# A change to a kernel

A Trainium2 kernel in Tile. Each change is traced through the code before it is run; then its result is given, and at the end why.

## The inputs

From the reference program:

~~~python
D_MODEL = 1024
BATCH = 1
SEQ = 128
DEPTH = 1
DEC_BATCH = 1
DEC_SEQ = 512
PAST_LEN = 256
GRID_W = 64
ML_HEADS = 4
ML_HEAD_DIM = D_MODEL // ML_HEADS
ML_WIDTH = ML_HEADS * ML_HEAD_DIM
DA_HEADS = 8
DA_HEAD_DIM = D_MODEL // (2 * DA_HEADS)
DA_V_DIM = 2 * DA_HEAD_DIM
DA_QK_WIDTH = 2 * DA_HEADS * DA_HEAD_DIM
DA_WIDTH = DA_HEADS * DA_V_DIM
D_FF = 2816
N_MOD = 9
N_GATE_COLS = 4 * ML_HEADS
CHUNK = 128
Q_BLOCK = 128
ROPE_BASE = 10000.0
EPS = 1e-6
IN_SIZES = (ML_WIDTH, ML_WIDTH, ML_WIDTH, ML_WIDTH, N_GATE_COLS,
            DA_QK_WIDTH, DA_QK_WIDTH, DA_WIDTH, D_MODEL, D_MODEL)
D_IN = 4 * ML_WIDTH + N_GATE_COLS + 2 * DA_QK_WIDTH + DA_WIDTH + 2 * D_MODEL
kernel_name = 'diffusion_hybrid_mlstm_diffattn_step'
~~~

The reference program's inputs, by name, type and shape:

~~~text
x_prompt: float32 [1, 128, 1024]
x_sample: float32 [1, 512, 1024]
c: float32 [1, 1024]
cache_k: float32 [1, 1, 256, 8, 2, 64]
cache_v: float32 [1, 1, 256, 8, 128]
state_C: float32 [1, 1, 2, 4, 256, 256]
state_n: float32 [1, 1, 2, 4, 256]
state_m: float32 [1, 1, 2, 4]
c_ctx: float32 [1024]
w_ada: float32 [1, 1024, 9216]
b_ada: float32 [1, 9216]
g_norm: float32 [1, 3, 1024]
ffn1_w1: float32 [1, 1024, 2816]
ffn1_w3: float32 [1, 1024, 2816]
ffn1_w2: float32 [1, 2816, 1024]
ffn2_w1: float32 [1, 1024, 2816]
ffn2_w3: float32 [1, 1024, 2816]
ffn2_w2: float32 [1, 2816, 1024]
w_in: float32 [1, 1024, 9232]
b_gate: float32 [1, 16]
g_qn: float32 [1, 64]
g_kn: float32 [1, 64]
lam_q1: float32 [1, 64]
lam_k1: float32 [1, 64]
lam_q2: float32 [1, 64]
lam_k2: float32 [1, 64]
g_sub: float32 [1, 128]
g_mh: float32 [1, 4, 256]
w_br_m: float32 [1, 1024, 1024]
w_br_d: float32 [1, 1024, 1024]
w_out: float32 [1, 1024, 1024]
~~~

## The kernel

This version passes the check below. Parts that the changes do not touch are left out, as marked.

~~~python
from contextlib import ExitStack, contextmanager
import concourse.bass as bass
import concourse.tile as tile
from concourse import mybir
from concourse._compat import with_exitstack
F32 = mybir.dt.float32
F32R = mybir.dt.float32r
BF16 = mybir.dt.bfloat16
AF = mybir.ActivationFunctionType
ALU = mybir.AluOpType
AX = mybir.AxisListType
PSUM = bass.MemoryType.PSUM
DRAM = bass.MemoryType.DRAM
D = 1024
# ... lines 15 to 19 left out
KT = D // 128
# ... lines 21 to 26 left out
def tile_trunk(ctx: ExitStack, tc: tile.TileContext, a: dict):
# ... lines 28 to 68 left out
    rawp = ctx.enter_context(tc.tile_pool(name="raw", bufs=2))
# ... lines 70 to 78 left out
    def load(pool, shape, src, **kw):
        t = pool.tile(shape, F32, **kw)
        dma(t, src)
# ... lines 82 to 110 left out
    def load_raw(src):
        return load(rawp, [128, 2048], src, tag="raw", name="raw")
    def split_into(h, lo, src, raw=None):
        raw = load_raw(src) if raw is None else raw
# ... lines 115 to 117 left out
    def split_w(src, pool=None, tag="w", raw=None):
        p = pool or wp
        h = p.tile([128, 2048], F32R, tag=tag + "H", name="wH")
        lo = p.tile([128, 2048], F32R, tag=tag + "L", name="wL")
        return split_into(h, lo, src, raw)
    def mm3(ps, lh, ll, rh, rl, first, last):
        mm(ps, lh, rh, start=first, stop=False)
        mm(ps, lh, rl, start=False, stop=False)
        mm(ps, ll, rh, start=False, stop=last)
# ... lines 127 to 129 left out
        def tile(self, shape, dtype, tag, name):
            i = self.order.pop(0)
            self.order.append(i)
            return self.pool.tile(shape, dtype, tag=f"b{i}", name=name)
# ... lines 134 to 137 left out
    def rstd_of(pool, ss, inv_n, shape, tag, bufs=1, ytag=None, ybufs=1):
# ... lines 139 to 146 left out
    class Stats:
# ... lines 148 to 151 left out
        def add(self, d):
# ... lines 153 to 160 left out
            if self.n < KT:
                self.at_vec = tt(vec, self.acc, self.acc, sq, ALU.add)
            else:
                self.end = sq
        def rstd(self, psum):
            ps = psum.tile([128, 512], F32, tag="mm", name="ps_ss")
            mm(ps[:, :HALF], ones, self.acc, start=True, stop=False)
            mm(ps[:, :HALF], ones, self.end, start=False, stop=True)
            return rstd_of(self.tmp, ps[:, :HALF], 1.0 / D, [128, HALF], "nr", ytag=("nry", "nsq")[self.hf], ybufs=1 + self.hf)
# ... lines 170 to 179 left out
    A11, S1, S2, A12, S3, A22, S4, A21 = range(8)
    Q = {(0, 0): A11, (1, 0): A12, (0, 1): A21, (1, 1): A22}
# ... lines 182 to 190 left out
        return psum.tile([128, 512], F32, tag="mm", name="ps_f")[:, :HALF]
    class Granule:
        def __init__(self, nk, fetch):
            self.nk, self.fetch = nk, fetch
        def load(self):
            self.raw = rawp.tile([128, 2048], F32, tag="raw", name="raw")[:, : 512 * self.nk].rearrange("p (k n) -> p k n", n=256)
            self.loaded = self.fetch(self.raw)
# ... lines 198 to 200 left out
        def parts(self, fp):
# ... lines 202 to 213 left out
            for i, t, o in [(A11, B, 0), (A12, B, nk * 128), (S4, C, 0)]:
                self.w[i] = [[w[:, o + 128 * k : o + 128 * k + 128] for k in range(nk)] for w in t]
        def sums(self):
# ... lines 217 to 221 left out
            for i, o in ((S1, 0), (S3, 128), (A22, 256 * nk), (S2, 256 * nk + 128)):
# ... lines 223 to 245 left out
    class Winograd:
        begun = None
        def operand_sums(self, pair):
            SS = {i: self.fp.tile([128, 2, 4, HALF], F32R, tag=f"s{i}", name="S") for i in (S1, S2, S3)}
            SS[S4] = self.place_of_fourth()
            self.ops = {A11: self.part[0, 0], A12: self.part[1, 0], A22: self.part[1, 1], **SS}
            a = [[[pair(2 * kh + r)[:, :, half(hf)] for hf in range(2)] for kh in range(2)] for r in range(2)]
            places = {
                S1: ((1, 1), (0, 1), (1, 1), ALU.add), S3: ((0, 1), (0, 0), (0, 1), ALU.subtract),
                S2: ((0, 0), (1, 1), (0, 0), ALU.subtract), S4: ((1, 0), (1, 0), (0, 0), ALU.subtract),
# ... lines 256 to 272 left out
            for f, i, r in (
                (terms, S1, 0), (terms, S1, 1), (terms, S3, 0), (low, S1, 0), (terms, S2, 0), (low, S1, 1), (terms, S3, 1),
                (terms, S2, 1), (low, S2, 0), (low, S2, 1),
# ... lines 276 to 283 left out
            return of((low, S3, 0), (low, S3, 1)), of((terms, S4, 0), (terms, S4, 1), (low, S4, 0), (low, S4, 1))
# ... lines 285 to 290 left out
        def copy_of(self, p, tag, bufs=1):
# ... lines 292 to 294 left out
        def products(self, work, between, then=(), ahead=None, prepared=False, narrow=0):
# ... lines 296 to 306 left out
            for i, (gr, A, done, used) in enumerate(work):
# ... lines 308 to 323 left out
                if i < narrow:
                    mm(Y, gr.w[A11][0][0], A(A11)[:, 0, 0], start=True, stop=True)
                into(X, A11, True)
                act(Y, X, AF.Copy)
                into(Z, S1, True)
# ... lines 329 to 336 left out
                into(Y, S2, False)
# ... lines 338 to 340 left out
                into(X, A12, False)
                done(0, 0, X, None)
                between(i, 1)
                into(Y, S3, False)
                u3 = copy_of(Y, "nry")
                if last:
                    done(1, 1, p5, u3)
                    into(Z, S4, False)
                    done(1, 0, Z, u2)
                    into(Y, A22, False)
# ... lines 351 to 353 left out
                def last4(into=into, done=done, Y=Y):
                    into(Y, A22, False)
                    done(0, 1, Y, None)
                def last3(into=into, done=done, Z=Z, u2=u2):
                    into(Z, S4, False)
# ... lines 359 to 364 left out
    class HalfStep(Winograd):
        def __init__(self, n, fp, tmp, psum, w1, w3, w2, summed):
# ... lines 367 to 371 left out
            self.up = [
                Granule(4, lambda raw, src=src: dma(raw, src)) for b in range(1, FB) for src in (w1[b], w3[b])
# ... lines 374 to 409 left out
        def gated_sums(self, SO):
            tt(vec, SO[:, S1], SO[:, A21], SO[:, A22], ALU.add)
            tt(vec, SO[:, S3], SO[:, A11], SO[:, A21], ALU.subtract)
            tt(vec, SO[:, S2], SO[:, S1], SO[:, A11], ALU.subtract)
            tt(vec, SO[:, S4], SO[:, A12], SO[:, S2], ALU.subtract)
        def up_done(self, b):
            box = {}
            def of_w1(f, hf, p, u):
                box[f, hf] = s = self.silu_tile(f, hf)
                if u is not None:
                    self.at_vec = tt(vec, s, p, u, ALU.add)
                    p = s
                act(s, p, AF.Silu)
            def of_w3(f, hf, p, u):
# ... lines 424 to 428 left out
                self.at_vec = tt(vec, box["SO"][:, self.Q[f, hf]], p, box.pop((f, hf)), ALU.mult)
# ... lines 430 to 444 left out
        def run_first(self, x, gate, final, between, ahead, freed):
            work, up = self.work, self.ops
            down = {q: [Whole(b1 - b0, self.fetch_w2(b0, b1, j)) for j in range(4)] for q, (b0, b1) in enumerate(FIRST_GROUPS) if q != 1}
            at = [
                [up[i] for i in (A11, S1, S2, A12)],
                [up[i] for i in (S3, S4, A22, A11, S1, S2, A12)],
                [up[S3], None, None, up[S1]],
            ]
            def fetch(q, i, eng=nc.gpsimd):
                b0, b1 = FIRST_GROUPS[q]
                return eng.dma_start(out=at[q][i][:, :, : b1 - b0].bitcast(F32), in_=self.g_dram[i, :, :, b0:b1, :])
            def moving(q, moves):
                return lambda i: fetch(q, moves[i]) if i in moves else None
            second = down[0][1].load
            down[0][1].load = lambda: None
            def used_last(i):
                if i in (A11, S1, S2, A12):
                    ins = fetch(0, (A11, S1, S2, A12).index(i), nc.sync)
                    if i == A12:
# ... lines 464 to 468 left out
            def unit(q, j, f, hf):
# ... lines 470 to 479 left out
                else:
                    self.at_vec = add_residual(x, p, 2 * j + f, hf, gate)
            def seven(j):
                def done(f, hf, p, u):
                    if u is not None:
                        p = self.add(p, u)
                    self.at_vec = add_residual(x, p, 2 * j + f, hf, gate)
                b0, b1 = FIRST_GROUPS[1]
                def used(i):
                    if j == 3 and i in (A11, S3):
                        fetch(2, {A11: 0, S3: 3}[i])
                    elif (j, i) == (3, S2):
# ... lines 492 to 495 left out
            for j in range(4):
                loaded = (down[0][j + 2] if j < 2 else mid[j - 2]).load()
                with tc.issue_after(loaded):
# ... lines 499 to 501 left out
                    for i in ((), (), (A11, S1), (S2,))[j]:
                        fetch(1, i, nc.sync)
# ... lines 504 to 510 left out
                for hf in range(2):
# ... lines 512 to 514 left out
                    if (j, hf) == (3, 0):
                        fetch(1, A12, nc.sync)
                        fetch(1, S3, nc.sync)
            def between_seven(i, hf):
                if (i, hf) == (0, 1):
                    with tc.issue_after(self.copied.ins):
                        fetch(1, A22, nc.scalar)
                        fetch(1, S4, nc.scalar)
                if (i, hf) == (3, 0):
                    for q, tag in ((1, "gA"), (2, "SO")):
                        at[2][q] = self.fp.tile([128, 2, 3, HALF], F32R, tag=tag, name="op")
                        with tc.issue_after(down[2][1].loaded):
                            fetch(2, q, nc.sync)
                between(len(work) + 4 + i, hf)
            self.products(work7, between_seven, down[2][:2], prepared=True)
            for j in range(4):
                if j < 2:
                    down[2][j + 2].load()
                if j < 3:
                    with tc.issue_after(self.at_vec.ins):
                        down[2][j + 1].split(self.fp if j < 2 else None)
                for hf in range(1 if j else 2):
                    between(len(work) + 8 + j, hf)
                    for f in range(2):
                        unit(2, j, f, hf)
                        final(2 * j + f, hf)
            for j in range(1, 4):
                for f in range(2):
                    unit(2, j, f, 1)
                    final(2 * j + f, 1)
        def run(self, x, gate, final, ahead, aside, add_pair):
            def nothing(*args):
                pass
            n = GROUPS[0][0]
            down = [Whole(n, self.fetch_w2(0, n, j)) for j in range(4)]
            up = self.ops
            at = [[up[i] for i in (A11, S1, S2, A12)], [up[i] for i in (S3, S4, A22)], None]
            def fetch(q, i, eng=nc.sync):
                b0, b1 = ((0, n), *GROUPS)[q]
                return eng.dma_start(out=at[q][i][:, :, : b1 - b0].bitcast(F32), in_=self.g_dram[i, :, :, b0:b1, :])
            work = self.up_work()
            second = down[1].load
            down[1].load = lambda: None
            def used_last(i):
                if i in (A11, S1, S2, A12):
                    ins = fetch(0, (A11, S1, S2, A12).index(i))
                    if i == A12:
                        with tc.issue_after(ins.ins):
                            second()
            work[-1][3] = used_last
            def between(i, at):
                if (i, at) == (0, 1):
                    with tc.issue_after(work[1][0].split_at):
                        aside(i, at)
                else:
                    aside(i, at)
            self.products(work, between, down[:2], ahead)
            x = x()
            def down_done(q, j):
                def done(f, hf, p, u):
                    d = 2 * j + f
                    if u is not None:
                        p = self.add(p, u)
                    add_residual(x, p, d, hf, gate)
                    if q == 2:
                        final(d, hf)
                def used(i):
                    if q == 1 and j == 3 and i in moves:
                        fetch(2, moves[i], nc.gpsimd)
                return done, used
            last = [
                [Granule(b1 - b0, self.fetch_w2(b0, b1, j)), lambda i, q=q: at[q][i], *down_done(q, j)]
                for q, (b0, b1) in zip((1, 2), GROUPS) for j in range(4)
            ]
            moves = {A11: S2, S1: A12, S2: S3, A12: A22, S3: S4}
            for j in range(4):
                ahead = down[j + 2] if j < 2 else last[j - 2][0]
                loaded = ahead.load()
                with tc.issue_after(loaded):
                    if j == 0:
                        for f in self.stores:
                            f()
                        at[1] += [self.fp.tile([128, 2, 4, HALF], F32R, tag=tag, name="op") for tag in ("gA", "SO")] + [at[0][0], at[0][3]]
                        at[2] = at[0][1:3] + at[1][:5]
                    for i in ((), (A11, S1), (S2, A12), (S3,))[j]:
                        fetch(1, i)
                if j < 3:
                    down[j + 1].split()
                else:
                    last[0][0].parts(self.fp)
                    last[0][0].sums()
                for hf in range(2):
                    for f in range(2):
                        p = acc_tile(self.psum)
                        for kh in range(2):
                            op = at[0][PLAIN_Q[kh, hf]]
                            for b in range(n):
                                w = [down[j].w(i, n * kh + b, f) for i in range(2)]
                                mm3(p, *w, op[:, 0, b], op[:, 1, b], kh + b == 0, kh == 1 and b == n - 1)
                        self.begun = begin_sum(x, p, 2 * j + f, hf, gate)
                    if j == 3:
                        fetch(1, (A22, S4)[hf], nc.gpsimd)
            def load_last(load=last[3][0].load):
                with tc.issue_after(load()):
                    for i in (A11, S1):
                        fetch(2, i)
            last[3][0].load = load_last
            def between_last(i, at):
                if (i, at) in ((0, 1), (1, 0), (2, 0), (3, 0)):
                    add_pair((2, 3, 0, 1)[i])
            self.products(last, between_last, prepared=True)
    csil_dram = dp.tile([2, D], F32, name="csil_dram")
    class Two(list):
        def __getitem__(self, idx):
            return list.__getitem__(self, idx[1])
    class Columns:
        def __init__(self, n):
            self.todo, self.then, self.next, self.left = list(range(n)), {}, [], [8] * (n // 8)
        def place(self, n, csil, load, ahead=2):
            self.n, self.csil, self.load, self.ahead = n, csil, load, ahead
            self.fetch()
        def fetch(self):
            while len(self.next) < min(self.ahead, self.n):
                gi, i = divmod(self.todo[len(self.next)], 2)
                self.next.append(self.load(a["w_ada_c"][gi, :, i]))
        def tile(self, behind=None):
            self.n -= 1
            n, (raw, junk) = self.todo.pop(0), self.next.pop(0)
            ct = 16 + n
            with ExitStack() as st:
                if behind is not None:
                    st.enter_context(tc.issue_after(behind.ins))
                for v in range(2):
                    placed(vec.tensor_tensor_reduce(
                        out=junk, in0=raw, in1=self.csil[:, v, :], op0=ALU.mult, op1=ALU.add, scale=1.0, scalar=0.0,
                        accum_out=mod[:, ct, v : v + 1],
                    ))
            self.fetch()
            m = n // 8
            self.left[m] -= 1
            if self.left[m] == 0:
                j = slice(16 + 8 * m, 24 + 8 * m)
                tt(vec, mod[:, j, :], mod[:, j, :], b_ada[:, j, None].to_broadcast([128, 8, 2]), ALU.add)
                if m in self.then:
                    self.then[m]()
    x_dram = dp.tile([128, KT, T], F32, name="x_dram")
    hh2 = []
    stats = []
    with ExitStack() as ph:
        fp = ph.enter_context(tc.tile_pool(name="ffn1", bufs=1))
        psum = Banks(ph.enter_context(tc.tile_pool(name="ps1", bufs=1, space=PSUM)))
        small = fp.tile([128, 768], F32, tag="gA", name="small")
        cpad = small[:, 0:256].rearrange("p (k n) -> p k n", k=KT)
        mrow = [small[:, 256 * (i + 1) : 256 * (i + 2)] for i in range(2)]
        vec.memset(cpad, 0.0)
        silu_table()
        act(cpad[:, :, 0:2], cT, AF.Silu)
        natural_log_exp()
        hs = HalfStep(1, fp, ntmp, psum, a["w1a"], a["w3a"], a["w2a"], range(*FIRST_GROUPS[1]))
        class Opening:
            def __init__(self):
                self.raw, self.row, self.rs, self.ss, self.sq = ({} for _ in range(5))
                self.x = [x_all[:, d, :] for d in range(KT)]
            def load(self, k):
                self.raw[k] = load(fp, [128, 2048], a["w_ada_k"][k], tag=("s1", "s2", "s4", "SO")[k % 4], name="raw_a")
            def bank(self, i, name):
                order, psum.order = psum.order, [i]
                t = psum.tile([128, 512], F32, tag="mm", name=name)
# ... lines 683 to 709 left out
            def rstd(self, hf):
# ... lines 711 to 713 left out
                ts(v, self.ss[hf], 1.0 / D, ALU.mult, EPS, ALU.add)
# ... lines 715 to 725 left out
                ps = psum.tile([128, 512], F32, tag="mm", name="ps_a")
# ... lines 727 to 737 left out
            def columns(self, k):
                row = self.row.pop(k)
                ps = psum.tile([128, 512], F32, tag="mm", name="ps_at")
# ... lines 741 to 745 left out
            def norm(self, hf, d):
# ... lines 747 to 755 left out
                self.at_vec = tt(vec, lo, self.x[d][:, half(hf)], h.bitcast(F32), ALU.subtract)
        W = [[wp.tile([128, 2048], F32R, tag="w" + t, name="wH") for t in "HL"] for _ in range(2)]
        raws = [rawp.tile([128, 2048], F32, tag="raw", name="raw") for _ in range(2)]
        PIECES = ((0, 2), (2, 4), (4, 6), (6, 8))
        def load_weights(i):
            k0, k1 = PIECES[i]
            for raw, src in zip(raws, (a["w1a"][0], a["w3a"][0])):
                dma(raw[:, 256 * k0 : 256 * k1], src[:, k0:k1])
# ... lines 764 to 804 left out
        start.columns(0)
# ... lines 806 to 817 left out
        for k in range(KT):
            def ahead(k=k):
                if k + 1 < KT:
                    start.columns(k + 1)
# ... lines 822 to 852 left out
        whole = [Whole(4, gr.fetch) for gr in hs.up[:2]]
# ... lines 854 to 860 left out
            if k + 2 < KT:
                if k in (1, 3):
                    start.divide(1, (k + 3) // 2)
                start.norm(1, k + 2)
            step(second, k, 1)
            if k == 5:
                whole[0].split(t=[((0, 2048, w1[0]),), ((0, 2048, w1[1]),)])
                hs.up[2].load()
                silu_table()
                for f in range(2):
                    hs.gate_plain(f, 0, (first[f, 0], first[f, 1]))
        end, at_act = start.at_vec, hs.at_act
        as_written[0] = False
        for f in range(2):
            hs.gate_plain(f, 1, (second[f, 0], second[f, 1]))
        def whole_units(w, gate, order):
            for f, hf in order:
                p = acc_tile(psum)
                for k in range(KT):
                    mm3(p, w.w(0, k, f), w.w(1, k, f), *hs.hh(k, hf), k == 0, k == KT - 1)
                gate(f, hf, p, None)
        whole_units(whole[0], gated[0], ((0, 1), (1, 1), (0, 0), (1, 0)))
        with tc.issue_after(end.ins), tc.issue_after(at_act.ins):
            third, fourth = hs.operand_sums(lambda r: x_all[:, 2 * r : 2 * r + 2, :])
        whole[1].split()
        hs.up[3].load()
        hs.store_g(hs.SO, 0)
        whole_units(whole[1], gated[1], ((0, 0), (1, 0), (0, 1), (1, 1)))
        with tc.issue_after(end.ins), tc.issue_after(at_act.ins):
            hs.work[0][0].parts(fp)
            hs.work[0][0].sums()
        columns = Columns(56)
        columns.then = {
            0: lambda: ts(half_m[:, 0], m_of(2), 0.5, ALU.mult), 2: lambda: scale_of(1, 4), 5: lambda: scale_of(2, 7),
            6: lambda: ts(half_m[:, 1], m_of(8), 0.5, ALU.mult),
        }
        def load_columns(src):
            raw = ada_p[0].tile([128, D], F32, tag="raw", name="raw_a", bufs=2)
            nc.gpsimd.dma_start(out=raw, in_=src)
            return raw, ada_p[1]
        ada = ExitStack()
        ada_p = []
        def begin_columns():
            with tc.issue_after(hs.work[1][0].split_at):
                fourth()
            x_stack.close()
            pool = ada.enter_context(tc.tile_pool(name="ada", bufs=1, side="right", reuse_waits="tile"))
            csil = pool.tile([128, 2, D], F32, name="csil")
            dma(csil, a["c_rows"].partition_broadcast(128))
            act(csil, csil, AF.Silu)
            nc.sync.dma_start(out=csil_dram, in_=csil[0:1])
            ada_p.extend((pool, pool.tile([128, D], BF16, name="junk")))
            columns.place(11, csil, load_columns)
        box = {}
        places = []
        def add_pair(g):
            ps = slice(2 * g, 2 * g + 2)
            nc.gpsimd.dma_start(out=box["x"][1][:, ps, :], in_=a["x"][:, ps, :], accum_op=ALU.add)
        def adds(i, at):
            if (i, at) in ((24, 1), (25, 0), (26, 0), (27, 0)):
                add_pair({24: 2, 25: 3, 26: 0, 27: 1}[i])
        def freed():
                t = hp.tile([128, 2, 2, 4, HALF], F32, tag="hL", name="ada").rearrange("p a b c n -> p (a b c n)")
                raws[:] = [t[:, :D], t[:, D : 2 * D]]
                junks[0] = t[:, 2 * D : 2 * D + D // 2].bitcast(BF16)
                columns.place(4, places[0], load_columns_down)
        def modulation(i, at):
            adds(i, at)
            if i < 20:
                if (i, at) == (2, 1):
                    begin_columns()
                if at and i in (3, 4, 5, 6, 7, 9, 11, 14, 15, 16, 17):
                    columns.tile(hs.at_vec)
                elif at and i == 18:
                    csil = fp.tile([128, 2, D], F32, tag="gB", name="csil")
                    places.append(csil)
                    dma(csil, csil_dram.partition_broadcast(128))
                    ada.close()
                    box["x"] = residual()
            elif at or 20 < i < 24 or i >= 28:
                if (i, at) == (20, 1):
                    with tc.issue_after(hs.at_act.ins):
                        natural_log_exp()
                    g = fp.tile([128, 2 * 4 * HALF], F32, tag="SO", name="ada")
                    raws[:] = [t[:, i * D : (i + 1) * D] for t in (g, fp.tile([128, 2 * 4 * HALF], F32, tag="gA", name="ada")) for i in range(2)]
                    raws.insert(0, raws.pop())
                    junks[:] = [g[:, 2 * D :].bitcast(BF16)]
                    columns.place(9, places[0], load_columns_down, 4)
                for _ in range(TILES.get((i, at), 0)):
                    columns.tile(hs.at_vec)
        raws, junks = [], []
        def load_columns_down(src):
            raws.append(raws.pop(0))
            nc.gpsimd.dma_start(out=raws[0], in_=src)
            return raws[0], junks[0]
        TILES = {(21, 0): 2, (21, 1): 2, (22, 0): 2, (22, 1): 1, (23, 0): 1, (23, 1): 1, (28, 0): 2, (28, 1): 1, (29, 0): 1}
        def resid():
            box["l"] = [box["x"][1][:, d, :] for d in range(KT)]
            return box["l"]
        def to_mixing(d, hf):
            if not stats:
                stats.extend(Stats(box["l"], h, ntmp) for h in range(2))
            stats[hf].add(d)
            if d % 2:
                dma(x_dram[:, d - 1 : d + 1, half(hf)], box["x"][1][:, d - 1 : d + 1, half(hf)])
            if (d, hf) == (2, 1):
                hh2.extend(hh_tiles(hp))
                norm2(psum, 0)
        def norm2(psum, hf):
            rs = stats[hf].rstd(psum)
            xa, (hH, hL), shift = box["x"][1], hh2, m_of(3)
            for g in range(4):
                xs = xa[:, 2 * g : 2 * g + 2, half(hf)]
                tt(vec, xs, xs, rs[:, None, :].to_broadcast([128, 2, HALF]), ALU.mult)
                for d in (2 * g, 2 * g + 1):
                    for s0, s1, j in SEGS[hf]:
                        xd, sc, sh = xa[:, d, s0:s1], scale[:, 1, d, j : j + 1], shift[:, d, j : j + 1]
                        act(hH[:, d, s0:s1], xd, AF.Identity, scale=sc, bias=sh)
                        if hf == 0:
                            act(xd, xd, AF.Identity, scale=sc, bias=sh)
# ... lines 981 to 993 left out
        p = psum.tile([128, 512], F32, tag="mm", name="ps_t")
# ... lines 995 to 1000 left out
        ps = [psum.tile([128, 512], F32, tag="mm", name="ps_t")[:, :256] for _ in jobs]
# ... lines 1002 to 1010 left out
        p = psum.tile([128, 512], F32, tag="mm", name="ps_p")
# ... lines 1012 to 1020 left out
    class Fill:
# ... lines 1022 to 1026 left out
        def granule(self, src, units):
            self.q.append([src, units, None, None])
# ... lines 1029 to 1071 left out
        def slot(self, least=1, weight=1.0):
# ... lines 1073 to 1101 left out
    att = ExitStack()
    qk = att.enter_context(tc.tile_pool(name="qk", bufs=1))
    psum = att.enter_context(tc.tile_pool(name="ps2", bufs=5, space=PSUM))
# ... lines 1105 to 1107 left out
        raw = load(rawp, [128, KT, 128], a["w_g"], tag="raw", name="wg_raw")
# ... lines 1109 to 1117 left out
    def gate_rows(gt, ps):
# ... lines 1119 to 1171 left out
        nc.sync.dma_start(out=decay, in_=dc_dram.partition_broadcast(128))
# ... lines 1173 to 1196 left out
            p = psum.tile([128, 4, 128], F32, tag="mm", name="ps_c")
# ... lines 1198 to 1203 left out
    def rope_place(of):
        if not in_pools:
            return rope_p[0].tile([128, 5, 256], F32, tag="pk", name="rope", bufs=2)
        return pair(of, 2, "rope").rearrange("p a b -> p (a b)").rearrange("p (t n) -> p t n", t=5)
# ... lines 1208 to 1239 left out
    def project_k(pr, now=lambda f: f()):
        def make():
            if pr % 2:
                t = pair("k", 3, "k_tok").rearrange("p a b -> p (a b)").rearrange("p (t n) -> p t n", t=5)
# ... lines 1244 to 1257 left out
            v_tok[pr] = t = ap.tile([128, 7, 256], F32, tag="vtok", name="v_tok")
# ... lines 1259 to 1265 left out
    class Head:
        def __init__(self, hd):
            self.hd = hd
            self.pr, self.h = divmod(hd, 2)
# ... lines 1270 to 1276 left out
            self.qpk = ap.tile([128, 5, 4, 64], F32R, tag="pk", name="qpk", bufs=2)
# ... lines 1278 to 1282 left out
            self.kpk = ap.tile([128, 5, 4, 64], F32R, tag="pk", name="kpk", bufs=2)
# ... lines 1284 to 1287 left out
                p = psum.tile([128, 2, 2, 128], F32R, tag="mm", name="ps_qkT")
# ... lines 1289 to 1294 left out
        def queries(self):
# ... lines 1296 to 1300 left out
            self.kp2 = ap.tile([128, 5, 4, 64], F32R, tag="pk", name="kp2", bufs=2)
            for i in range(2):
                self.at_vec = tt(vec, self.kp2[:, :, i::2, :], self.kv, self.kpk[:, :, i::2, :].bitcast(F32), ALU.subtract)
            ck = load(ap, [128, 2, 256], a["cache_kd"][:, self.hd], tag="asq", name="ck")
# ... lines 1305 to 1339 left out
        def mix(self, qi):
# ... lines 1341 to 1344 left out
            self.mixed = stt(p0[:, :w], p1[:, :w], r, p0[:, :w], ALU.mult, ALU.add)
# ... lines 1346 to 1352 left out
                p = psum.tile([128, 4, 128], F32, tag="mm", name="ps_wT")
# ... lines 1354 to 1360 left out
            p = psum.tile([128, 512], F32, tag="mm", name="ps_o")
# ... lines 1362 to 1374 left out
        def finish(self):
            aT = ap.tile([128, T], F32, tag="asq", name="aT")
            for i0, n in ((0, 4), (4, 1)):
                p = psum.tile([128, 4, 128], F32, tag="mm", name="ps_aT")
# ... lines 1379 to 1381 left out
            nc.sync.dma_start(out=aT_dram[:, self.hd, :], in_=aT)
# ... lines 1383 to 1401 left out
    def pair(tag, i, name):
        return in_pools[tag].tile([128, 2, T], F32, tag=f"{tag}{i}", name=name)
    def pairs(tag, name):
        return [pair(tag, i, name) for i in range(4)]
    def load_columns_raw(src):
        t = rawp.tile([128, 2048], F32, tag="raw", name="raw_a")
        dma(t[:, :D], src)
        return t[:, :D], t[:, D : D + D // 2].bitcast(BF16)
    mqT, mkT = {}, {}
    def q_evac(h):
        mqT[h] = pair("q", h, "mqT")
        return lambda p, mt, hf: act(mqT[h][:, mt, half(hf)], p, AF.Copy, scale=0.0625)
    def k_evac(h, by_act=False):
        mkT[h] = pair("k", h, "mkT")
# ... lines 1416 to 1424 left out
    def feature(src, evac):
        fill.granule(src, lambda: feat_units(psum, evac()))
    def token(project):
        src, make = project
        fill.granule(src, lambda: tok_units(psum, make()))
# ... lines 1430 to 1440 left out
    def gate_unit(src, dst, g, pool):
        feature(src[g], lambda: gate_evac(dst, g, pool))
# ... lines 1443 to 1473 left out
    class Gates(Winograd):
        def __init__(self, fp, tmp, psum):
            self.fp, self.tmp, self.psum = fp, tmp, psum
            self.part = {(kh, hf): Of(kh, hf) for kh in range(2) for hf in range(2)}
            self.work = [
                [Granule(4, lambda raw, src=src[g]: dma(raw, src)), lambda i: self.ops[i], self.done(dst, g), lambda i: None]
                for g in range(3) for src, dst in ((a["w_gd"], gd_dram), (a["w_gm"], gm_dram))
# ... lines 1481 to 1498 left out
    with tc.issue_after(stats[0].at_act.ins), tc.issue_after(stats[0].at_vec.ins):
        w_q = split_w(src_q)
    with tc.issue_after(stats[1].at_act.ins), tc.issue_after(stats[1].at_vec.ins):
# ... lines 1502 to 1509 left out
    heads = [Head(hd) for hd in range(8)]
# ... lines 1511 to 1523 left out
    def tables():
        tab0 = rope_p[0].tile([128, 4, 4, 64], F32, tag="pk", name="tab0", bufs=2)
        cosT, sinT, lamv = tab0[:, 0], tab0[:, 1], tab0[:, 2]
        g_q, g_k = (load(qk, [128, 64], a[n].partition_broadcast(128), name=n) for n in ("g_qn", "g_kn"))
# ... lines 1528 to 1530 left out
        nc.sync.dma_start(out=lamv, in_=a["lam"].partition_broadcast(128))
# ... lines 1532 to 1541 left out
        nlam[0] = qk.tile([128, 1], F32, name="nlam")
        stt(nlam[0], lexp[:, 1:2], -LAM_INIT, lexp[:, 0:1], ALU.add, ALU.subtract)
        for nm, g in (("q", g_q), ("k", g_k)):
            A = qk.tile([128, 4, 64], F32, name="ropeA" + nm)
            B = qk.tile([128, 4, 64], F32, name="ropeB" + nm)
            gsw = tab0[:, 3, 2, :]
            tt(vec, A, cosT, g[:, None, :].to_broadcast([128, 4, 64]), ALU.mult)
            vec.tensor_copy(gsw.rearrange("p (h s j) -> p h s j", s=2, j=16), g.rearrange("p (h s j) -> p h s j", s=2, j=16)[:, :, ::-1, :])
            tt(vec, B, sinT, gsw[:, None, :].to_broadcast([128, 4, 64]), ALU.mult)
            tabs.append((A, B, g))
    early = ExitStack()
    rope_p[0] = early.enter_context(tc.tile_pool(name="early", bufs=1, side="right", reuse_waits="tile"))
    def between(i, at):
        if at and i < 4:
            with tc.issue_after(G.work[i + 1][0].split_at):
                (lambda: None, tables, *ropes)[i]()
        elif (i, at) == (len(G.work) - 2, 0):
            fill.q[0][3] = load_raw(fill.q[0][0])
        elif (i, at) == (len(G.work) - 1, 1):
            fill.prefetch(0)
    G.products(G.work, between, narrow=2)
    wide.close()
    early.close()
    right.close()
    ap = att.enter_context(tc.tile_pool(name="att", bufs=1, reuse_waits="tile"))
    rope_p[0] = ap
    gt = gates.enter_context(tc.tile_pool(name="gates", bufs=1))
    heads[0].pack()
    fill.units(3)
    heads[0].queries()
    fill.units(2)
    heads[0].keys(0)
    fill.units(2)
    heads[0].keys(1)
    with tc.issue_after(heads[0].at_vec.ins), tc.issue_after(heads[0].at_act.ins):
        rows = gate_rows(gt, ps_g)
        next(rows)
    fill.units(2)
    fill.eager = False
    ROWS = {(0, 0): 1, (1, 0): 1, (1, 1): 1, (2, 0): 2}
    def aside(hd, qi, part):
        if hd == 0:
            for _ in range(ROWS.get((qi, part), 0)):
                next(rows, None)
        if part == 0:
            with written():
                fill.low()
        if part == 1 and hd == 1 and qi in (1, 2):
            gate_load(qi - 1)
        if part == 0 and hd == 1 and qi in (2, 3):
            gate_cols()
    two, one = (1, 1), (1, 0)
    UNITS = {
        0: (two, two, two, two, two, (1, 1, 1)), 1: (two, two, two, one, one, (1,)),
        2: (two, two, two, two, two, (1, 1, 1)), 3: (two, two, two, one, one, (1,)),
        4: (two, two, two, two, two, (1, 1, 1)), 5: (two, two, two, two, one, (1,)),
        6: (one,) * 5 + ((0, 0, 0),), 7: (one,) * 4 + ((0, 0),),
    }
    late = None
    for hd in range(8):
        H = heads[hd]
        odd = hd % 2
        for qi in range(5):
            n = UNITS[hd][qi]
            with written():
                H.scores(qi)
                if qi > 0:
                    H.turn(qi - 1)
                H.soft(qi)
            aside(hd, qi, 0)
            fill.units(n[0])
            with written():
                H.mix(qi)
            if late is not None:
                late()
                late = None
            if qi > 0:
                with written():
                    H.values(qi - 1)
            if qi == 3 and hd < 7:
                with written():
                    heads[hd + 1].pack()
            aside(hd, qi, 1)
            if (hd, qi) == (0, 2):
                begin_pools()
            fill.units(n[1])
            with written():
                fill.ahead()
        n = UNITS[hd][-1]
        with written():
            H.turn(4)
        if hd < 7:
            N = heads[hd + 1]
            N.queries()
            fill.units(n[0])
            with written():
                H.values(4)
            H.finish_norm()
            if odd:
                for i in range(5):
                    fill.one()
                    if i in (0, 1):
                        N.keys(i)
                    if i == 1:
                        with written():
                            fill.ahead()
            else:
                N.keys(0)
                fill.units(n[1])
                N.keys(1)
                with written():
                    fill.ahead()
                fill.units(n[2])
            late = H.finish
        else:
            fill.eager = True
            fill.units(1)
            H.values(4)
            H.finish_norm()
            fill.drain(5)
            with written():
                H.finish()
    att.close()
    ml = ExitStack()
    ada = ExitStack()
    ada_p = ada.enter_context(tc.tile_pool(name="ada2", bufs=1, side="right"))
    mp = ml.enter_context(tc.tile_pool(name="ml", bufs=1, reuse_waits="tile"))
    psum = ml.enter_context(tc.tile_pool(name="ps3", bufs=8, space=PSUM, reuse_waits="tile"))
    mask = load(mp, [128, 2, 128], a["mask"], name="mask")
    fill.pace(1.4, 1)
    class Memory:
        def __init__(self, h):
            self.h = h
        def load(self, fetch=nc.sync.dma_start):
            h = self.h
            self.P = mp.tile([128, 5, 2, 128], F32, tag="P", name="P", bufs=2)
            self.va = mp.tile([128, 5, 258], F32, tag="va", name="va", bufs=2)
            for d in range(2):
                fetch(
                    out=self.P[:, :, d, :], in_=nm_dram[32 * d + h].partition_broadcast(128).rearrange("p (c t) -> p c t", c=5)
                )
            fetch(out=self.va[:, :, 0:256], in_=v_dram[h])
            vec.memset(self.va[:, :, 256:257], 1.0)
# ... lines 1685 to 1695 left out
            p = psum.tile([128, 512], F32, tag="mm", name="ps_k")
# ... lines 1697 to 1699 left out
            p = psum.tile([128, 512], F32, tag="mm", name="ps_st")
# ... lines 1701 to 1706 left out
        def cell(self, i, d, accumulate, inter, update):
            h = self.h
            hd = 4 * d + h
            va, hs, C = self.va, self.hs, self.C[d]
            p1 = psum.tile([128, 512], F32, tag="mm", name="ps_n1")
# ... lines 1712 to 1715 left out
            if inter:
                p2 = psum.tile([128, 512], F32, tag="mm", name="ps_n2")
# ... lines 1718 to 1721 left out
                act(num, p2, AF.Copy, scale=cols[:, i, 2, hd : hd + 1])
                tt(vec, num, p1, num, ALU.add)
            if update:
                wv_ = mp.tile([128, 258], F32, tag="wv", name="wv", bufs=2)
                act(wv_, va[:, i, :], AF.Copy, scale=cols[:, i, 1, hd : hd + 1])
# ... lines 1727 to 1731 left out
                    p3 = psum.tile([128, 512], F32, tag="mm", name="ps_u")
# ... lines 1733 to 1740 left out
                else:
                    nc.sync.dma_start(out=a["new_c"][d, h], in_=new)
            den = mp.tile([128, 1], F32, tag="den", name="den", bufs=4)
            ts(den, num[:, 256:257], cols[:, i, 3, hd : hd + 1], ALU.max)
            stt(den, num[:, 256:257], -1.0, den, ALU.mult, ALU.max)
            self.at_vec = vec.reciprocal(den, den)
            if accumulate:
                stt(hs[:, i, :], num[:, 0:256], den, hs[:, i, :], ALU.mult, ALU.add)
            else:
                act(hs[:, i, :], num[:, 0:256], AF.Copy, scale=den)
        def gate(self):
            h = self.h
            self.so = load(mp, [128, 2, T], o_dram[:, 2 * h : 2 * h + 2, :], tag="so", name="so")
            act(self.so, self.so, AF.Ln, bias=1.0)
            act(self.so, self.so, AF.Exp, scale=-1.0)
            self.g = load(mp, [128, 256], a["g_mh"][h].partition_broadcast(128), tag="g_mh", name="g_mh")
        def stats(self):
            ss = mp.tile([128, 5], F32, tag="hss", name="hss")
            for i in range(5):
                junk = mp.tile([128, 256], F32, tag="hjunk", name="hjunk")
                act(junk, self.hs[:, i, :], AF.Square, accum_out=ss[:, i : i + 1])
            self.rs = rstd_of(mp, ss, 1.0 / 256, [128, 5], "hs")
        def finish(self, i):
            hs, so = self.hs, self.so
            stt(hs[:, i, :], hs[:, i, :], self.rs[:, i : i + 1], self.g, ALU.mult, ALU.mult)
            p = psum.tile([128, 512], F32, tag="mm", name="ps_hT")
            for dt in range(2):
                tr(p[:, dt * 128 : (dt + 1) * 128], hs[:, i, dt * 128 : (dt + 1) * 128], ident)
            tok = slice(i * 128, (i + 1) * 128)
            tt(vec, so[:, :, tok], p[:, 0:256].rearrange("p (a b) -> p a b", a=2), so[:, :, tok], ALU.mult)
            if self.h == 3:
                for dt in range(2):
                    z = zHL[6 + dt]
                    act(z[0][:, tok], so[:, dt, tok], AF.Copy)
                    tt(vec, z[1][:, tok], so[:, dt, tok], z[0][:, tok].bitcast(F32), ALU.subtract)
            elif i == 4:
                nc.sync.dma_start(out=zT_dram[:, 2 * self.h : 2 * self.h + 2, :], in_=so)
    def split_part(src, dst):
        act(dst[:, 0], src, AF.Copy)
        tt(vec, dst[:, 1], src, dst[:, 0].bitcast(F32), ALU.subtract)
        return dst[:, 0], dst[:, 1]
    aHL = []
    def attended():
        k = len(aHL)
        if k % 3 == 0:
            attended.raw = load(rawp, [128, min(3, KT - k), T], aT_dram[:, k : min(k + 3, KT), :], tag="raw", name="a_raw")
        if k < 4:
            t = in_pools["k"].tile([128, 2, T], F32R, tag=f"k{k}", name="aHL")
        else:
            tag = ("ktok", "P", "va", "hs")[k - 4]
            t = mp.tile([128, 2, T], F32R, tag=tag, name="aHL", bufs=2)
        aHL.append(split_part(attended.raw[:, k % 3], t))
    mem = [Memory(h) for h in range(4)]
    in_order[0] = True
    mem[0].load(dma)
    mem[0].load_c()
    csil2 = ada_p.tile([128, 2, D], F32, name="csil")
    dma(csil2, csil_dram.partition_broadcast(128))
    in_order[0] = False
    columns.place(12, csil2, load_columns_raw, 1)
    with written():
        fill.units(2)
    for i in range(5):
        mem[0].prep(i)
        fill.slot(0, 0.5)
    for h in range(4):
        m = mem[h]
        later = [[] for _ in range(10)]
        if h < 3:
            mem[h + 1].load()
            for i in range(5):
                later[3 + i].append(lambda i=i: mem[h + 1].prep(i))
        if h > 0:
            for i in range(5):
                later[4 + i].append(lambda i=i: mem[h - 1].finish(i))
        if h == 3:
            for k in range(KT):
                later[2 + k].append(attended)
        later[9].append(m.gate)
        steps = [(s, 0, s >= 2, True, s < 3) if d == 0 else (3 - s, 1, s >= 2, True, s < 3) for s in range(4) for d in range(2)]
        steps += [(4, d, d == 1, False, True) for d in range(2)]
        for n, (st, then) in enumerate(zip(steps, later)):
            if st[0] == 4 and st[1] == 0 and h < 3:
                mem[h + 1].load_c()
            m.cell(*st)
            if n in ((3, 5, 7, 8), (1, 3, 6, 8), (1, 3, 5, 7), ())[h]:
                columns.tile(m.at_vec)
            for f in then:
                f()
            fill.slot(0)
        m.stats()
    fill.drain()
    y1 = pairs("q", "y1")
    zH, zL = hh_tiles(hp)
    zHL = [(zH[:, k], zL[:, k]) for k in range(KT)]
    sig = [None]
    def gate_of(src, g, mt, hf, **kw):
        if (mt, hf) == (0, 0):
            sig[0] = kw.pop("pool").tile([128, 2, T], F32, name="sig", **kw)
            nc.sync.dma_start(out=sig[0], in_=src[:, 2 * g : 2 * g + 2, :])
            act(sig[0], sig[0], AF.Sigmoid)
        return sig[0][:, mt, half(hf)]
    def d_evac(g):
        def f(p, mt, hf):
            t = gate_of(gd_dram, g, mt, hf, pool=mp, tag=("ktok", "P", "va", "hs")[g], bufs=2)
            ml_vec[0] = tt(vec, y1[g][:, mt, half(hf)], p, t, ALU.mult)
        return f
    ml_vec = [None]
    for g in range(4):
        fill.granule(a["w_brd"][g], feat_units(psum, d_evac(g), aHL))
    for i in range(5):
        fill.one()
        mem[3].finish(i)
    for k in range(6):
        if k % 3 == 0:
            raw = load(rawp, [128, 3, T], zT_dram[:, k : k + 3, :], tag="raw", name="z_raw")
        act(zH[:, k], raw[:, k % 3], AF.Copy)
        tt(vec, zL[:, k], raw[:, k % 3], zH[:, k].bitcast(F32), ALU.subtract)
    turn = ["ktok", "so"]
    def load_columns_so(src):
        turn.append(turn.pop(0))
        t = mp.tile([128, 2, T], F32, tag=turn[0], name="raw_a", bufs=1 + (turn[0] == "ktok")).rearrange("p a t -> p (a t)")[:, :D]
        nc.gpsimd.dma_start(out=t, in_=src)
        return t, junk
    junk = mp.tile([128, 2, 258], F32, tag="N", name="junk", bufs=1).rearrange("p a n -> p (a n)")[:, : D // 2].bitcast(BF16)
    columns.place(5, csil2, load_columns_so, 2)
    for k in range(11):
        fill.one()
        if k % 2 == 0 and columns.n:
            columns.tile(ml_vec[0])
    ml.close()
    mix.close()
    psum = Banks(ctx.enter_context(tc.tile_pool(name="ps4", bufs=1, space=PSUM, reuse_waits="tile")))
    tmp = ctx.enter_context(tc.tile_pool(name="tmp", bufs=1))
    out = ExitStack()
    zp = out.enter_context(tc.tile_pool(name="yy", bufs=1))
    x_pairs = [pair("k", i, "x") for i in range(2)]
    with tc.tile_pool(name="gate", bufs=1, reuse_waits="tile") as gp:
        junk = gp.tile([128, D], BF16, name="junk")
        turn = [2, 3]
        def load_columns_pair(src):
            turn.append(turn.pop(0))
            raw = pair("k", turn[0], "raw_a").rearrange("p a t -> p (a t)")[:, :D]
            nc.gpsimd.dma_start(out=raw, in_=src)
            return raw, junk
        columns.place(7, csil2, load_columns_pair, 2)
# ... lines 1887 to 1903 left out
        while fill.q:
            fill.units(2)
            if columns.n:
                columns.tile(ml_vec[0])
                if not columns.n:
                    x_pairs += [pair("k", i, "x") for i in range(2, 4)]
                    for g in range(2, 4):
                        nc.sync.dma_start(out=x_pairs[g], in_=x_dram[:, 2 * g : 2 * g + 2, :])
    ada.close()
# ... lines 1913 to 1923 left out
    raw = load_raw(a["w_out"][3])
# ... lines 1925 to 1966 left out
    W = [split_w(src) for src in (a["w1b"][0], a["w3b"][0])]
    out.close()
    queries_of.close()
    hs.fp = ctx.enter_context(tc.tile_pool(name="ffn2", bufs=1, reuse_waits="tile"))
# ... lines 1971 to 1991 left out
    def load_columns_pair(src):
        raw = pair("k", 2, "raw_a").rearrange("p a t -> p (a t)")[:, :D]
        nc.gpsimd.dma_start(out=raw, in_=src)
        return raw, places[2]
    def add_pair(g):
        nc.gpsimd.dma_start(out=x_pairs[g], in_=x2_dram[:, 2 * g : 2 * g + 2, :], accum_op=ALU.add)
    def aside(i, at):
# ... lines 1999 to 2001 left out
        elif (i, at) == (1, 1):
            places.extend(pair("k", j, n).rearrange("p a t -> p (a t)")[:, :D] for j, n in ((0, "csil"), (1, "csil"), (3, "junk")))
            for v in range(2):
                nc.sync.dma_start(out=places[v], in_=csil_dram[v].partition_broadcast(128))
            columns.place(8, Two(places[:2]), load_columns_pair, 1)
        elif at and 3 <= i < 3 + 15 and i % 2 == 1:
            columns.tile(hs.at_vec)
# ... lines 2009 to 2013 left out
    hs.run(
        residual_pairs, half_m[:, 1], lambda d, hf: nc.sync.dma_start(out=a["y"][:, d, half(hf)], in_=x[d][:, half(hf)]),
        third, aside, add_pair,
# ... lines 2017 to 2051 left out
    at = 0
# ... lines 2053 to 2129 left out
~~~

## The check

Each version is built for the chip and then run in the instruction-level simulator with its race detector on. The run must end, and the outputs must be finite and agree with the reference within bounds. A version can fail by a data race, a semaphore race, a deadlock, NaN or inf, wrong values, a read of memory that it has not written, or a refusal by the build. The simulator fills memory that was never written with NaN and refuses most reads of bytes that still belong to an earlier tile. Tile gives a tile its slot at its first write; tiles of one tag take their slots in the order in which the code first writes them, while other ready work may be reordered; a deadlock over slots is found when the kernel is built.

## Change 1, to the kernel above

~~~diff
--- before.py
+++ after.py
@@ -1598,6 +1598,14 @@
         6: (one,) * 5 + ((0, 0, 0),), 7: (one,) * 4 + ((0, 0),),
     }
     late = None
+    def begin_columns_att():
+        t = [pair(tag, i, "ada").rearrange("p a t -> p (a t)")[:, :D] for tag, i in (("k", 2), ("k", 3), ("q", 2), ("q", 3))]
+        for v in range(2):
+            nc.sync.dma_start(out=t[v], in_=csil_dram[v].partition_broadcast(128))
+        def load_columns_att(src):
+            nc.gpsimd.dma_start(out=t[2], in_=src)
+            return t[2], t[3][:, : D // 2].bitcast(BF16)
+        columns.place(12, Two(t[:2]), load_columns_att, 1)
     for hd in range(8):
         H = heads[hd]
         odd = hd % 2
@@ -1624,6 +1632,9 @@
             aside(hd, qi, 1)
             if (hd, qi) == (0, 2):
                 begin_pools()
+                begin_columns_att()
+            if hd > 0 and columns.n:
+                columns.tile(H.mixed)
             fill.units(n[1])
             with written():
                 fill.ahead()
@@ -1797,7 +1808,7 @@
     csil2 = ada_p.tile([128, 2, D], F32, name="csil")
     dma(csil2, csil_dram.partition_broadcast(128))
     in_order[0] = False
-    columns.place(12, csil2, load_columns_raw, 1)
+    columns.place(0, csil2, load_columns_raw, 1)
     with written():
         fill.units(2)
     for i in range(5):
@@ -1823,8 +1834,6 @@
             if st[0] == 4 and st[1] == 0 and h < 3:
                 mem[h + 1].load_c()
             m.cell(*st)
-            if n in ((3, 5, 7, 8), (1, 3, 6, 8), (1, 3, 5, 7), ())[h]:
-                columns.tile(m.at_vec)
             for f in then:
                 f()
             fill.slot(0)
~~~

### Trace

1. The hunks, in order.
 - Hunk 1 adds `begin_columns_att`. It takes four tiles from `in_pools` under tags k2, k3, q2 and q3, sliced to `[128, 1024]` F32. Two sync DMAs write the k2 and k3 tiles. `load_columns_att` writes q2 from the gpsimd queue and hands out q3 as bf16 junk. `columns.place(12, ..., 1)` follows.
 - Hunk 2 calls it at `(hd, qi) == (0, 2)`, right after `begin_pools()`, and runs `columns.tile(H.mixed)` once per `qi` for `hd > 0` while `columns.n` is nonzero.
 - Hunk 3 changes the later `place(12, csil2, ...)` to `place(0, ...)`.
 - Hunk 4 removes the twelve `columns.tile(m.at_vec)` calls from the memory loop.

2. Count of columns. The earlier places give 11, 4 and 9. The 13 calls of `TILES` (2+2+2+1+1+1+2+1+1) match 4+9. That makes 24. The new place gives 12, then 5, 7 and 8 follow: 24+12+20 = 56, equal to `Columns(56)`. The removed tuples had 4+4+4 = 12 entries, so the count is preserved. With `place(0, ...)`, `fetch` runs `while len(self.next) < min(1, 0)`, which is false at once, and `self.csil` is replaced by the next place before any `tile` call.

3. Trips of the new call. At hd = 0 nothing runs, because of `hd > 0`. At hd = 1, qi = 0..4, columns 1 to 5 run. At hd = 2 columns 6 to 10 run. At hd = 3, qi = 0 and 1 give columns 11 and 12, after which `columns.n` is 0. So the last user of the two csil tiles, of the raw tile and of the junk tile is the column at (3, 1).

4. Are the operands legal? `pair` returns `[128, 2, T]` F32, flattened to 2T columns. `rope_place` views the same shape as `t=5` by 256, so 2T = 1280 and `[:, :D]` fits. Junk is 512 F32 seen as 1024 bf16. `csil[:, v, :]` on a `Two` returns `list.__getitem__(self, idx[1])`, which is `t[v]`, `[128, 1024]`. All are SBUF operands of VectorE, and later code uses the same form. `csil_dram` is written in `begin_columns`, long before. `H.mixed` is assigned in `mix`, which runs before the new call in the same trip. No objection to shapes or names arises.

5. Is q2 safe as a single raw tile? `tile` pops the raw, issues two `tensor_tensor_reduce` reads, then calls `fetch`, which writes the same tile again. These are accesses to one tile object, so Tile orders the write after the reads. The cost is speed only. A consequence matters below: q2 is one tile rewritten for each column, not twelve tiles, so it is not released until the reads of column 12.

6. Who else takes these four tags while the columns are open? The printed lines name several:
 - `project_k`: `if pr % 2: t = pair("k", 3, "k_tok")`, which is tag k3 for pr = 1 and pr = 3.
 - `rope_place`: `return pair(of, 2, "rope")` once `in_pools` is filled, so tag q2 or k2 depending on `of`.
 - `q_evac` and `k_evac`: `mqT[h] = pair("q", h, "mqT")` and `mkT[h] = pair("k", h, "mkT")`, so all four tags for h = 2 and 3.
 The pools' `bufs` is set in left-out lines, presumably inside `begin_pools`; `pair` passes no `bufs` of its own. Single buffering fits the way the later code hands each tag on from one use to the next.

7. When does `k_tok` of pr = 1 come in code order relative to the csil tile on k3? `pair` indexes `in_pools[tag]`, and `rope_place` tests `if not in_pools`, so the dictionary is empty until `begin_pools()` at (0, 2). Hence `pair("k", 3, "k_tok")` cannot execute before that call. `begin_columns_att()` is the next statement, and it writes `t[1]`, tag k3, immediately by DMA. The `make` of a granule is called as fill units run, and the next `fill.units(n[1])` comes after. Unless `begin_pools` itself starts that projection in unseen lines, csil holds k3 first and `k_tok` of pair 1 is second under that tag.

8. When is `k_tok` of pr = 1 needed? `self.pr, self.h = divmod(hd, 2)` puts heads 2 and 3 on pr = 1. `heads[hd + 1].pack()` for head 2 runs at (1, 3), and `N.queries()` and `N.keys(0)` for head 2 run at the end of hd = 1. `pack` works on the projected tokens, with `qpk` and `kpk` built there, so the projection of pair 1 must be written before then.

9. Does the csil tile on k3 get released by that time? By step 3 only five of twelve columns have been issued when hd = 1 ends. Columns 6 to 12 still read `t[1]` through `self.csil[:, v, :]` with v = 1. Tile releases a tile only after all its accessors, so `k_tok` of pr = 1 waits on column 12.

10. What does column 12 wait for? It runs under `tc.issue_after(behind.ins)` with `behind = heads[3].mixed` at qi = 1. That instruction is the combination of head 3's two softmax maps, which come from head 3's scores, hence from its packed keys, hence from `k_tok` of pr = 1. Columns 6 to 10 equally stand behind head 2's `mixed`. The circle is: the write of `k_tok`(1) needs slot k3; slot k3 needs columns 6 to 12; those need `mixed` of heads 2 and 3; those need `k_tok`(1).

11. Can reordering break the circle? Other ready work may move, but tiles of one tag are first written in code order, and each remaining edge is a data dependency or the explicit `issue_after` edge. Neither bends. A second buffer under k3 would, but nothing printed shows one.

12. The other tags, briefly. A rope tile for pair 1 on q2 or k2, if taken after (0, 2), meets the same wait, since raw on q2 and csil on k2 also live until column 12. Which `of` is passed and when is left out, so this is supporting only. For `mqT[2..3]` and `mkT[2..3]` the queue order is left out. The `pr = 3` key tile comes after column 12 and is harmless in itself.

13. Could this surface instead as a read of another tile's bytes? Slots are handed over only on release, so the conflict appears as a wait that never ends rather than as corrupted keys.

14. Weighing. Arithmetic, shapes and the column count hold. The decisive fault is the lifetime of the csil tile on k3, spanning heads 1 to 3 while the keys of heads 2 and 3 need the same slot. The forecast is a deadlock over slots, found when the kernel is built. The remaining doubt rests on the unseen pool `bufs` and on what `begin_pools` does.

Verdict before the run: it deadlocks (chance of passing: 7 in 100).

### Result

The version deadlocked.

~~~text
DeadlockException: Deadlock detected!
Tile v_tok_7543 (needed by I-7544, InstDMACopy from kernel.py::1259) is waiting for a slot of tag 'vtok' of pool 'att' (bufs=1); all of that tag's slots are held by v_tok_5903.
Tile k_tok_6549 (needed by I-6575, InstActivation from kernel.py::44) is waiting for a slot of tag 'k3' of pool 'mlk' (bufs=1); all of that tag's slots are held by ada_6543.
Tile kp2_6818 (needed by I-6819, InstTensorTensor from kernel.py::46) is waiting for a slot of tag 'pk' of pool 'att' (bufs=2); all of that tag's slots are held by kpk_6651, qpk_6648.
Tile ps_wT_6795 (needed by I-6796, InstMatmult from kernel.py::63) is waiting for a slot of tag 'mm' of pool 'ps2' (bufs=5); all of that tag's slots are held by ps_t_6550, ps_t_6610, ps_t_6654, ps_t_6704, ps_t_6742.
Tile raw_7274 (needed by I-7275, InstDMACopy from kernel.py::75) is waiting for a slot of tag 'raw' (without tag= or offset=, a tile's tag is its name) of pool 'raw' (bufs=2); all of that tag's slots are held by raw_6792, raw_7064.
If the tiles on a line above must be live at the same time, raise bufs= for their tag or give some of them another tag.
  line 2136, in kernel: build(nc, {k: v.shape for k, v in o.items()})
  line 2121, in build: with tile.TileContext(nc, schedule_with_timeline_sim=True) as tc:
~~~

## Trying a fix

Steps 7 to 10 found it: on the message's third line `k_tok_6549`, pair 1's keys, waits for `k3`, held by `ada_6543`, the second csil tile. The five `ps_t` tiles holding `mm` follow from it. Columns must finish behind head 0, whose `mixed` needs no pair 1 keys.

~~~diff
--- before.py
+++ after.py
@@ -1634,6 +1634,7 @@
                 begin_pools()
                 begin_columns_att()
-            if hd > 0 and columns.n:
-                columns.tile(H.mixed)
+            if hd == 0 and qi > 1:
+                for _ in range(4):
+                    columns.tile(H.mixed)
             fill.units(n[1])
             with written():
~~~

Trips (0, 2), (0, 3) and (0, 4) take four columns each, so the count stays twelve and all four tiles are released without head 1. The last column stands before the fifth blocked `ps_t`, so one `mm` slot should still turn over for head 0. The risk is that held slots and left-out ordering rules close another circle at (0, 4), or that an unseen rope tile does; the failing run's progress to `ps_wT_6795` speaks against both. Chance of passing: 82 in 100.

The patched version passed the check.

The run confirms that twelve columns in head 0's last three trips let the build finish and the outputs agree; the patched version was not run on a chip. The patch cures the fault and gives up the spread over heads 1 to 3. "Columns must finish behind head 0" is too strong: before the change they ran after `att.close()`. That the five `ps_t` tiles follow from the `k3` wait, and that the last column precedes the fifth, were guesses from tile numbers. The message lists `ps_wT_6795` as a tile that still waits for an `mm` slot, and the failing run had no columns in head 0, so it spoke against neither risk; the passing run does.

## Why change 1 failed

The deciding rule comes from Tile: a slot passes on only when all accessors of its tile are done, and tiles of one tag are first written in code order. Before the change these columns ran after `att.close()`, with raw tiles from `rawp` and csil in `csil2`, so they held no `k3` slot while attention needed it.

On a chip. The build stops while the instructions are being ordered, so no program exists and nothing reaches a chip.

The trace in hindsight. Steps 7 to 10 decided it and hold. Steps 6 and 7 rested on left-out lines for `bufs` and for the order of the two k3 tiles; the message settles both. Step 12's rope tiles are not named by the message, and the patched version did not deadlock over them. The trace did not see the `mm` slots filling with `ps_t` tiles, which likely stalls attention even before head 2.

To carry over. When work is moved and borrows a slot of a tag, find the next tile in code order that must wait for that slot. Check that no access to the borrowing tile depends, through `issue_after`, data or a wait for another slot, on what that next tile feeds.
